# A change to a kernel

A Trainium2 kernel in raw Bass. Each change is traced through the code before it is run; then its result is given, and at the end why.

## The inputs

From the reference program:

~~~python
D_MODEL = 1024
BATCH = 1
SEQ = 256
DEPTH = 2
HEAD_DIM = 64
POOL_WINDOWS = (2, 4, 8, 16)
POOL_GROUPS = 4
POOL_GROUP_DIM = 64
POOL_WIDTH = POOL_GROUPS * POOL_GROUP_DIM
DIFF_HEADS = 4
DIFF_V_DIM = 2 * HEAD_DIM
DIFF_QK_WIDTH = DIFF_HEADS * 2 * HEAD_DIM
DIFF_WIDTH = DIFF_HEADS * DIFF_V_DIM
SB_HEADS = 4
SB_WIDTH = SB_HEADS * HEAD_DIM
FOX_HEADS = 4
FOX_WIDTH = FOX_HEADS * HEAD_DIM
N_BRANCHES = 4
BRANCH_WIDTHS = (POOL_WIDTH, DIFF_WIDTH, SB_WIDTH, FOX_WIDTH)
MIX_WIDTH = POOL_WIDTH + DIFF_WIDTH + SB_WIDTH + FOX_WIDTH
IN_SPLITS = (POOL_WIDTH,
             DIFF_QK_WIDTH, DIFF_QK_WIDTH, DIFF_WIDTH,
             SB_WIDTH, SB_WIDTH, SB_WIDTH,
             FOX_WIDTH, FOX_WIDTH, FOX_WIDTH, FOX_HEADS,
             N_BRANCHES * D_MODEL)
D_IN = sum(IN_SPLITS)
D_FF = -(-(8 * D_MODEL) // (3 * 256)) * 256
Q_BLOCK = 128
ROPE_THETA = 10000.0
NORM_EPS = 1e-6
kernel_name = 'hybrid_gated_parallel_mixers'
_drawn_inputs = setup_inputs
def setup_inputs(seed: int = 0) -> dict:
    key = jax.random.key(seed)
    ks = jax.random.split(key, 22)
    branch_row_scale = jnp.concatenate(
        [jnp.full((w,), w ** -0.5, jnp.float32) for w in BRANCH_WIDTHS])[:, None]
    return {
        'x': _normal(ks[0], (BATCH, SEQ, D_MODEL), 1.0),
        'attn_norm': 1.0 + _normal(ks[1], (DEPTH, D_MODEL), 0.02),
        'ffn_norm': 1.0 + _normal(ks[2], (DEPTH, D_MODEL), 0.02),
        'w_in': _normal(ks[3], (DEPTH, D_MODEL, D_IN), D_MODEL ** -0.5),
        'b_gate': _normal(ks[4], (DEPTH, N_BRANCHES, D_MODEL), 0.1),
        'b_forget': 3.0 + _normal(ks[5], (DEPTH, FOX_HEADS), 0.5),
        'pool_w': _normal(ks[6], (DEPTH, POOL_GROUPS, POOL_GROUP_DIM, POOL_GROUP_DIM), POOL_GROUP_DIM ** -0.5),
        'pool_scale': 1.0 + _normal(ks[7], (DEPTH, POOL_WIDTH), 0.02),
        'diff_q_norm': 1.0 + _normal(ks[8], (DEPTH, HEAD_DIM), 0.02),
        'diff_k_norm': 1.0 + _normal(ks[9], (DEPTH, HEAD_DIM), 0.02),
        'diff_subln': 1.0 + _normal(ks[10], (DEPTH, DIFF_V_DIM), 0.02),
        'lam_q1': _normal(ks[11], (DEPTH, HEAD_DIM), 0.1),
        'lam_k1': _normal(ks[12], (DEPTH, HEAD_DIM), 0.1),
        'lam_q2': _normal(ks[13], (DEPTH, HEAD_DIM), 0.1),
        'lam_k2': _normal(ks[14], (DEPTH, HEAD_DIM), 0.1),
        'fox_q_norm': 1.0 + _normal(ks[15], (DEPTH, HEAD_DIM), 0.02),
        'fox_k_norm': 1.0 + _normal(ks[16], (DEPTH, HEAD_DIM), 0.02),
        'w_branch': _normal(ks[17], (DEPTH, MIX_WIDTH, D_MODEL), 1.0) * branch_row_scale,
        'w_out': _normal(ks[18], (DEPTH, D_MODEL, D_MODEL), D_MODEL ** -0.5),
        'w_ffn_up': _normal(ks[19], (DEPTH, D_MODEL, 2 * D_FF), D_MODEL ** -0.5),
        'w_ffn_down': _normal(ks[20], (DEPTH, D_FF, D_MODEL), D_FF ** -0.5),
    }
def setup_inputs(seed=0):
    import zlib
    import numpy as np
    out = dict(_drawn_inputs(seed))
    spreads = {}
    factors = {'ffn_norm': 3.148,
     'pool_scale': 4.962,
     'diff_q_norm': 5.343,
     'diff_k_norm': 5.142,
     'diff_subln': 5.259,
     'lam_q1': 2.732,
     'lam_q2': 2.81,
     'lam_k2': 2.675,
     'fox_q_norm': 8.0,
     'fox_k_norm': 8.0}
    for name, (base, spread) in spreads.items():
        noise = np.random.default_rng([zlib.crc32(name.encode()), seed]).standard_normal(out[name].shape)
        drawn = base * np.exp(spread * noise) if base else spread * noise
        out[name] = __import__('jax').numpy.asarray(drawn.astype(out[name].dtype))
    for name, factor in factors.items():
        out[name] = (out[name] * factor).astype(out[name].dtype)
    return out
~~~

## The kernel

This version passes the check below. Parts that the changes do not touch are left out, as marked.

~~~python
import math
from contextlib import ExitStack
import numpy as np
import concourse.bass as bass
from concourse import mybir
F32 = mybir.dt.float32
F32R = mybir.dt.float32r
BF16 = mybir.dt.bfloat16
I32 = mybir.dt.int32
ALU = mybir.AluOpType
ACT = mybir.ActivationFunctionType
AX_X = mybir.AxisListType.X
# ... lines 13 to 16 left out
D = 1024
# ... lines 18 to 23 left out
OFF = dict(u=0, dq=256, dk=768, dv=1280, sq=1792, sv=2304, fk=2816, f=3328, gate=3332)
# ... lines 25 to 29 left out
ITEMS = [
    ("dq", "w_in", [(OFF["dq"], 512)], KD),
    ("ss", "w_in", [(OFF["sq"], 512)], KD),
    ("dk", "w_in", [(OFF["dk"], 512)], KD),
    ("svfq", "w_in", [(OFF["sv"], 512)], KD),
    ("fkfv", "w_in", [(OFF["fk"], 512)], KD),
    ("dv", "w_in", [(OFF["dv"], 512)], KD),
# ... lines 37 to 57 left out
        if name == ("out", 0):
            units += [(n, 0), (n, 2), (n + 1, 0), (n + 1, 2), (n, 4), (n, 6), (n + 1, 4), (n + 1, 6)]
            n += 2
        elif name == ("down", 0):
            for k in range(0, KF - 4, 2):
                units += [(n, k), (n + 1, k)]
            units += [(n, KF - 4), (n, KF - 2), (n + 1, KF - 4), (n + 1, KF - 2)]
            n += 2
        else:
            units += [(n, k) for k in item_k(n)[::2]]
            n += 1
    return units
UNITS = plan_units()
U = len(UNITS)
FIRST = {}
for _u, (_n, _k) in enumerate(UNITS):
    FIRST.setdefault(ITEMS[_n][0], _u)
LAST = {ITEMS[_n][0]: _u for _u, (_n, _k) in enumerate(UNITS)}
GROUPS = {FIRST["dq"]: 4, LAST[("out", 1)] - 3: 4, FIRST[("ffg", 0)]: 4, U - 4: 4}
RAW = 6
NPARAM = 8 * HD + 2 * P + 7
RING = 5
WARM = 48
MASKS_AT = 12
AHEAD = 4
assert (OFF["gate"] + 8 * NC, U) == (7428, 144)
G0 = FIRST[("gate", 0)]
B0 = FIRST[("branch", 0, 0)]
O0 = FIRST[("out", 0)]
F0 = FIRST[("ffg", 0)]
JOBS = [("diff", h) for h in range(4)] + [("fox", p) for p in range(2)]
def timetable(*entries):
    table = {}
    for slot, stage, *args in entries:
        table.setdefault(slot, []).append((stage, *args))
    return table
MIXING_PE = [
    (9, "tr_ss"), (14, "sb_scores", 0), (18, "sb_sums", 0), (20, "sb_out", 0), (20, "sb_scores", 1), (23, "sb_sums", 1),
    (25, "sb_out", 1), (25, "scores", "diff", 0), (30, "tr_probs", "diff", 0), (30, "scores", "diff", 1),
    (30, "pv", "diff", 0), (35, "cum"), (35, "scores", "diff", 2), (35, "tr_probs", "diff", 1), (37, "scores", "diff", 3),
    (37, "pv", "diff", 1), (37, "tr_forget"), (39, "tr_probs", "diff", 2), (42, "pv", "diff", 2), (42, "tr_probs", "diff", 3),
    (42, "scores", "fox", 0), (42, "pv", "diff", 3), (47, "tr_probs", "fox", 0), (47, "scores", "fox", 1), (47, "pool_a"),
    (47, "pv", "fox", 0), (50, "pool_b"), (52, "tr_probs", "fox", 1), (56, "pv", "fox", 1), (68, "tr_merged", 0),
    (73, "tr_merged", 1)]
_PE = [(0, "tr_norm", "attn", 0, 1)] + MIXING_PE + [(F0, "tr_norm", "ffn", 0, 1)]
_PE.sort(key=lambda e: e[0])
PE_TIMETABLE = timetable(*_PE)
BIAS_AT = [G0 + 1 + 4 * g for g in range(8)]
PE_MID = {0: [("tr_norm", "attn", 1, 0), ("tr_norm", "attn", 1, 1)],
          F0 - 4: [("tr_norm", "ffn", 0, 0)],
          F0: [("tr_norm", "ffn", 1, 0), ("tr_norm", "ffn", 1, 1)]}
PE_NEXT = ("tr_norm", "attn", 0, 0)
def stage_parts(stage, *args):
    if stage == "tr_norm":
        which, t, b = args
        return [((stage, which, t, b), "ABTO"[2 * t + b])]
    if stage == "tr_ss":
        return [((stage, t), "TO"[t]) for t in range(TT)]
    if stage in ("cum", "pool_a", "pool_b", "tr_forget"):
        return [((stage,), "T")]
    if stage in ("sb_scores", "sb_sums"):
        return [((stage, args[0]), "AB")]
    if stage == "sb_out":
        return [((stage, args[0]), "O")]
    if stage == "scores":
        kind, h = args
        return [((stage, kind, h), "AB")]
    if stage == "tr_probs":
        return [((stage, *args), "T" if args[0] == "diff" else "TO")]
    if stage == "pv":
        return [((stage, *args), "O")]
    if stage == "tr_merged":
        return [((stage, args[0], t), ("AB", "TO")[args[0]][t]) for t in range(TT)]
    raise ValueError(stage)
STAGE_EVENTS = [e for e, _ in stage_parts(*PE_NEXT)]
for _u in range(U):
    for _s in PE_TIMETABLE.get(_u, []) + PE_MID.get(_u, []):
        STAGE_EVENTS += [e for e, _ in stage_parts(*_s)]
QUAD = 32
NQUAD = P // QUAD
# ... lines 138 to 150 stand in the diff
        SPREAD_AT.setdefault(_u + AHEAD + _a, []).append((("act", _p), _a))
# ... lines 152 to 159 stand in the diff
    (42, "softmax", "fox", 0), (46, "sigmoid", 0, 0), (46, "probs_evac", "fox", 0), (48, "softmax", "fox", 1),
    (48, "pool_evac_a"), (48, "sigmoid", 0, 1), (48, "sigmoid", 1, 0), (48, "sigmoid", 1, 1), (48, "pv_evac", "fox", 0),
    (49, "pool_evac_b"), (52, "probs_evac", "fox", 1), (53, "sigmoid", 2, 1), (53, "sigmoid", 2, 0), (55, "diff_evac", 1),
    (55, "diff_evac", 0), (56, "pv_evac", "fox", 1), (60, "sigmoid", 3, 0), (61, "sigmoid", 3, 1), (69, "merged_evac", 0),
# ... lines 164 to 176 stand in the diff
    (71, "merged_evac", 1)]
def evacuations(mixing, *branches):
    norms = [(0, "residual", "down", 1, 1), (0, "gain", "attn", 1, 1),
             (0, "norm_evac", "attn", 0, 0), (0, "norm_evac", "attn", 0, 1), (0, "squares", "attn", 0),
             (1, "norm_evac", "attn", 1, 0), (1, "norm_evac", "attn", 1, 1), (1, "squares", "attn", 1)]
    ffn = [(F0 - 3, "residual", "out", 0, 0), (F0 - 3, "gain", "ffn", 0, 0),
           (F0 - 3, "residual", "out", 0, 1), (F0 - 3, "gain", "ffn", 0, 1),
           (F0 - 1, "residual", "out", 1, 0), (F0 - 1, "gain", "ffn", 1, 0),
           (F0 - 1, "norm_evac", "ffn", 0, 0),
           (F0, "residual", "out", 1, 1), (F0, "gain", "ffn", 1, 1), (F0, "norm_evac", "ffn", 0, 1), (F0, "squares", "ffn", 0),
           (F0 + 1, "norm_evac", "ffn", 1, 0), (F0 + 1, "norm_evac", "ffn", 1, 1), (F0 + 1, "squares", "ffn", 1), (F0 + 2, "norm_ffn")]
    for p in range(NPAIR):
        ffn += [(FIRST[("ffu", p)], "ff_gate", p)]
    ffn += [(FF_DONE[NPAIR], "ff_gate", NPAIR)]
    for p, u in enumerate(FF_DONE):
        ffn += [(u, "ff_up", p), (FF_TURN[p], "act_turn", p), (FF_TURN[p] + 6, "act_evac", p)]
    ffn += [(U - 3, "residual", "down", 0, 0), (U - 3, "gain", "attn", 0, 0),
            (U - 3, "residual", "down", 0, 1), (U - 3, "gain", "attn", 0, 1),
            (U - 1, "residual", "down", 1, 0), (U - 1, "gain", "attn", 1, 0)]
    return sorted(norms + mixing + list(branches) + ffn, key=lambda e: e[0])
BRANCHES = [(LAST[("branch", _j, _n)] + 1, "branch", _j, _n) for _j in range(2) for _n in range(4)]
NORM_AHEAD = ("norm_evac", "attn", 0, 0)
ACT_ORDER = evacuations(MIXING_ACT)
DVE_ORDER = evacuations(MIXING_DVE, *BRANCHES)
ACT_TIMETABLE, DVE_TIMETABLE = timetable(*ACT_ORDER), timetable(*DVE_ORDER)
def evac_events(order):
    out = []
    for _, *s in order:
        if s[0] == "norm_evac":
            out += [("norm", *s[1:])]
        elif s[0] == "pool_evac_b":
            out += [("pool", 0), ("pool", 1)]
        elif s[0] == "sb_evac":
            out += [("sb", s[1])]
        elif s[0] == "pv_evac" and s[1] == "fox":
            out += [("fox", s[2])]
        elif s[0] == "diff_evac":
            out += [("diff", s[1])]
        elif s[0] == "merged_evac":
            out += [("merged", s[1], t) for t in range(TT)]
        elif s[0] == "act_evac":
            out += [("act", s[1], t) for t in range(TT)]
    return out
def constant_blocks():
    q = np.arange(P)
    key, col = q[:, None], q[None, :]
    blocks = {}
    blocks["ident"] = np.eye(P)
    blocks["causal"] = np.where(col > key, NEG, 0.0)
    blocks["strict_neg"] = np.where(key >= col, NEG, 0.0)
    blocks["minus_upto"] = (key <= col) * -1.0
    blocks["minus_from"] = (key >= col) * -1.0
    blocks["minus_ones"] = -np.ones((P, P))
    half = HD // 2
    inv = np.float32(10000.0) ** (-np.arange(half, dtype=np.float32) / np.float32(half))
    ang = np.arange(SEQ, dtype=np.float32)[:, None] * inv[None, :]
    cos, sin = np.cos(ang), np.sin(ang)
    cc = np.concatenate([cos, cos], 1).reshape(TT, P, HD)
    ss = np.concatenate([-sin, sin], 1).reshape(TT, P, HD)
    blocks["cos"] = cc.transpose(1, 0, 2).reshape(P, -1)
    blocks["sin"] = ss.transpose(1, 0, 2).reshape(P, -1)
    lam = [0.8 - 0.6 * math.exp(-0.3 * layer) for layer in range(DEPTH)]
    blocks["lam"] = np.tile(np.array(lam), (P, 1))
    blocks["one_minus_lam"] = np.tile(1.0 - np.array(lam), (P, 1))
    src, dst = np.arange(SEQ)[:, None], np.arange(SEQ)[None, :]
    assert REACH >= P + max(POOL_WINDOWS) - 1
    for g, w in enumerate(POOL_WINDOWS):
        band = ((src <= dst) & (src > dst - w)) / np.minimum(dst + 1, w) - (src == dst)
        blocks[f"band0_{g}"] = band[0:P, 0:REACH]
        blocks[f"band1_{g}"] = band[P:, P:]
    return {n: np.ascontiguousarray(b, dtype=np.float32) for n, b in blocks.items()}
def build(nc, x, attn_norm, ffn_norm, w_in, b_gate, w_branch, w_out, w_ffn_up, w_ffn_down, consts, params, turned_x, out):
    cblocks = constant_blocks()
    ccol, ncol = {}, 0
    for name, block in cblocks.items():
        ccol[name] = (ncol, block.shape[1])
        ncol += block.shape[1]
    first_band = ccol["band0_0"][0]
    weights = {"w_in": w_in, "w_branch": w_branch, "w_out": w_out, "w_up": w_ffn_up, "w_down": w_ffn_down}
    with ExitStack() as ctx:
# ... lines 257 to 277 left out
        x_sb = sb("x_sb", [P, TT, D])
        hT = [sb("hT_hi", [P, KD, SEQ], F32R, align=LINE), sb("hT_lo", [P, KD, SEQ], F32R, align=LINE)]
        wide = sb("wide", [P, TT, 4 * D])
        con = sb("con", [P, ncol])
        masks = sb("masks", [P, 3, P], BF16)
        sums = sb("sums", [P, 2, P], F32R)
        bias = sb("bias", [P, 2, NC])
        parameters = sb("parameters", [P, NPARAM])
        gains = parameters[:, 0:4 * HD].rearrange("p (n d) -> p n d", n=4)
        lamv = parameters[:, 4 * HD:8 * HD].rearrange("p (n d) -> p n d", n=4)
        poolw = parameters[:, 8 * HD:8 * HD + 2 * P].rearrange("p (n d) -> p n d", n=2)
        b_f, psc, subln = (parameters[:, 8 * HD + 2 * P + a:8 * HD + 2 * P + b] for a, b in ((0, 4), (4, 6), (6, 7)))
        ropeA = sb("ropeA", [P, 2, TT, HD])
        ropeB = sb("ropeB", [P, 2, TT, HD])
        small = sb("small", [P, 16])
        gsub, neglam, lam_e, lam_s = small[:, 7:8], small[:, 8:9], small[:, 9:11], small[:, 11:13]
        warm = sb("warm", [P, P], BF16)
        stat = sb("stat", [P, 80])
        eps_heads = sb("eps_heads", [P, TT])
        row_max = sb("row_max", [P, 4])
        inverse = sb("inverse", [P, 4])
        y_norm = {"attn": sb("y_attn", [P, TT]), "ffn": sb("y_ffn", [P, TT])}
        ssq = sb("ssq", [P, TT, 2])
        nmx = sb("nmx", [P, 4])
        den = sb("den", [P, 4])
        fg = sb("fg", [P, 5, 8])
        mixing = ExitStack()
        oT = [sb("oT_hi", [P, 10, SEQ], F32R, mixing, LINE), sb("oT_lo", [P, 10, SEQ], F32R, mixing, LINE)]
        queries = [sb(f"queries_{part}", [P, 4, SEQ], F32R, mixing, LINE) for part in ("hi", "lo")]
        keys = [sb(f"keys_{part}", [P, 4, SEQ], F32R, mixing) for part in ("hi", "lo")]
        qT = {"dq": queries, "dk": keys, "fq": queries, "fk": keys}
        sT = keys
        sticks = ExitStack()
        softplus = [sb(f"softplus_{part}", [P, 2, 384], F32R, sticks) for part in ("hi", "lo")]
        sticks.close()
        v_d = sb("v_d", [P, TT, 512], F32, mixing)
        fox_gained = sb("fox_gained", [P, TT, 512], F32, mixing)
        foxes = {"fq": fox_gained[:, :, 0:256], "fk": fox_gained[:, :, 256:512]}
        o_d = sb("o_d", [P, TT, 4, P], F32, mixing)
        v_s = sb("v_s", [P, TT, 256], F32, mixing)
        v_f = sb("v_f", [P, TT, 256], F32, mixing)
        forget_rows = sb("forget_rows", [P, P + 16], F32, mixing)
        forget_window = {(w, t): forget_rows[:, 8 * i + 4 * t:8 * i + 4 * t + P] for i, w in enumerate(("fq", "fk")) for t in range(TT)}
        forgets = {w: forget_rows[:, 8 * i:8 * i + P].rearrange("p (h r) -> p h r", h=4)[:, :, 0:8]
                   .rearrange("p h (t f) -> p t h f", t=TT) for i, w in enumerate(("fq", "fk"))}
        forgetsT = {"fq": queries[0][:, 2, :], "fk": keys[0][:, 2, :]}
        sb1 = sb("sb1", [P, 2, 384], F32, mixing)
        sb2 = sb("sb2", [P, 2, 384], F32, mixing)
        expd = sb2
        probs_room = sb("probs_room", [P, 1152], F32, mixing)
        probs_diff = probs_room[:, 0:384]
        probs_of = {"diff": [probs_diff[:, :]], "fox": [sb1[:, 0, :], sb1[:, 1, :]]}
        probsT = probs_room[:, 384:1152].rearrange("p (i q) -> p i q", i=2)
        mixing.close()
        ffn_area = ExitStack()
        aT = [sb("aT_hi", [P, KF, SEQ], F32R, ffn_area, LINE), sb("aT_lo", [P, KF, SEQ], F32R, ffn_area, LINE)]
        ffn_area.close()
        def scratch(t, n, width=512):
            return wide[:, t, 2048 + n * 512:2048 + n * 512 + width]
        XN, TA, TB, SQ = range(4)
        def xn(which, t):
            at, width = {"dq": (2048, 512), "dk": (0, 512), "fq": (512, 256), "fk": (768, 256), "fox": (512, 512)}[which]
            return wide[:, t, at:at + width]
        pool_u = [v_s[:, t, :] for t in range(TT)]
        pooledT = foxes["fq"][:, :, :]
        first_gain = wide[:, 0, 0:KD]
        first_x = wide[:, 0, KD:KD + KD * SEQ].rearrange("p (k q) -> p k q", k=KD)
        def hn(t):
            return wide[:, t, 0:D]
        gain_row = {"ffn": wide[:, 0, D:2 * D], "attn": wide[:, 1, D:2 * D]}
        def merged(t):
            return wide[:, t, 0:D]
        def ff_tmp(t, p, width):
            return wide[:, t, 2048 + 1024 * (p % 2):2048 + 1024 * (p % 2) + width]
        def quads(words):
            return words.rearrange("p (g t k q) -> p g t k q", g=NQUAD, t=TT, k=4)
        early = (quads(wide[:, 0, D:2 * D]), quads(wide[:, 1, D:2 * D]))
        late = (quads(v_d[:, :, :].rearrange("p t d -> p (t d)")), quads(o_d[:, :, :, :].rearrange("p t h d -> p (t h d)")))
        normed_place = (quads(wide[:, 0, 0:D]), quads(wide[:, 1, 0:D]))
        unused = (quads(o_d[:, :, :, :].rearrange("p t h d -> p (t h d)")), quads(probs_room[:, 0:D]))
# ... lines 358 to 364 stand in the diff
            return part[:, blocks[0]:blocks[1], t * P:(t + 1) * P].rearrange("p k (g q) -> p k g q", g=NQUAD)
        def act_blocks(p):
            return 4 * p, 4 * p + FF_BLOCKS[p]
        def ff_act(t, p, width):
            return wide[:, t, 2560 + 1024 * (p % 2):2560 + 1024 * (p % 2) + width]
        def c(name):
            a, w = ccol[name]
            return con[:, a:a + w]
        bulk = ctx.enter_context(nc.psum_tensor("bulk", [P, 2, TT, NC], F32))
        bankAB = ctx.enter_context(nc.psum_tensor("bankAB", [P, 2, NC], F32))
        bankT = ctx.enter_context(nc.psum_tensor("bankT", [P, NC], F32))
        bankO = ctx.enter_context(nc.psum_tensor("bankO", [P, NC], F32))
        bank = {"A": bankAB[:, 0, :], "B": bankAB[:, 1, :], "T": bankT[:, :], "O": bankO[:, :]}
        y_attn, y_ffn = y_norm["attn"], y_norm["ffn"]
        def item_bank(layer, n, t):
            return bulk[:, (layer * NITEM + n) % 2, t, :]
        raw_loaded = [sem(f"raw_loaded{s}") for s in range(RAW)]
        hi_ready = signal("hi_ready", range(U))
        lo_ready = signal("lo_ready", range(U))
        unit_done = signal("unit_done", range(U))
        early_done = signal("early_done", EARLY)
        stage_done = signal("stage_done", STAGE_EVENTS, -2 * TT)
        lhs_hi = signal("lhs_hi", evac_events(ACT_ORDER), KD - 2 - 2 * TT)
        lhs_lo = signal("lhs_lo", evac_events(DVE_ORDER), KD - 2 * TT)
        warm_ready, bands_loaded = sem("warm_ready"), sem("bands_loaded")
        consts_loaded, params_loaded = sem("consts_loaded"), sem("params_loaded")
        x_loaded = [sem(f"x_loaded{t}") for t in range(TT)]
        turned_x_loaded = [sem(f"turned_x_loaded{e}") for e in range(KD // 2)]
        first_x_loaded, first_tile_hi = [sem(f"first_x_loaded{k}") for k in range(2)], sem("first_tile_hi")
        first_tile_loaded = [sem(f"first_tile_loaded{u}") for u in range(2)]
        first_tile_ready = sem("first_tile_ready")
        gain_loaded = {"attn": sem("attn_gain_loaded"), "ffn": sem("ffn_gain_loaded")}
        bias_loaded = [sem("bias_loaded0"), sem("bias_loaded1")]
        stored, last_sum = sem("stored"), sem("last_sum")
        all_but_last_done, last_columns_done = sem("all_but_last_done"), sem("last_columns_done")
        masks_ready, fills_ready = sem("masks_ready"), sem("fills_ready")
        act_step, vec_step, pool_step = sem("act_step"), sem("vec_step"), sem("pool_step")
        squares = signal("squares", [(w, t) for w in ("dq", "dk", "fq", "fk") for t in range(TT)])
        normed = signal("normed", [(w, t) for w in ("dq", "dk", "fox") for t in range(TT)])
        rotated = signal("rotated", [(w, t) for w in ("dq", "dk", "fq", "fk") for t in range(TT)])
        tables_ready = signal("tables_ready", ["rope"])
        u_ready = signal("u_ready", range(TT))
        forget_in = signal("forget_in", range(TT))
        forget_ln = signal("forget_ln", ["ln"])
        forget_out = signal("forget_out", ["softplus", "aug"])
        pooled = signal("pooled", ["pooled"])
        turned = [(w, t) for w in ("dq", "dk") for t in range(TT)] + ["fq", "fk"]
        qkT_ready = signal("qkT_ready", turned)
        forgetsT_ready = signal("forgetsT_ready", ["both"])
        qkT_hi = signal("qkT_hi", turned)
        sT_hi = signal("sT_hi", range(TT))
        ss_staged = signal("ss_staged", range(TT))
        sT_ready = signal("sT_ready", range(TT))
        sb_ln = signal("sb_ln", range(2))
        sb_sp = signal("sb_sp", range(2))
        sb_hi = signal("sb_hi", range(2))
        sb_lo = signal("sb_lo", range(2))
        sb_w = signal("sb_w", range(2))
        v_ready = signal("v_ready", [(v, t) for v in ("sv", "fv", "dv") for t in range(TT)])
        jobs = JOBS
        maxed = signal("maxed", jobs)
        exped = signal("exped", jobs)
        probs_ready = signal("probs_ready", jobs)
        probsT_ready = signal("probsT_ready", jobs)
        o_d_ready = signal("o_d_ready", range(4))
        o_sq = signal("o_sq", ["squares"])
        o_normed = signal("o_normed", ["normed"])
        lam_exp = signal("lam_exp", ["exp"])
        lam_sum = signal("lam_sum", ["sum", "lam"])
        gate_ready = signal("gate_ready", [(g, t) for g in range(8) for t in range(TT)])
        gate_open = signal("gate_open", [(n, t) for n in range(4) for t in range(TT)])
        gated = signal("gated", [(j, n, t) for j in range(2) for n in range(4) for t in range(TT)])
        summed = signal("summed", [(j, n) for j in range(2) for n in (1, 2)])
        merged_ready = signal("merged_ready", [(j, t) for j in range(2) for t in range(TT)])
        x_out = signal("x_out", [(t, j) for t in range(TT) for j in range(2)])
        x_down = signal("x_down", [(t, j) for t in range(TT) for j in range(2)])
        sumsq = {w: signal(f"sumsq_{w}", [(t, j) for t in range(TT) for j in range(2)]) for w in ("attn", "ffn")}
        hn_ready = {w: signal(f"hn_ready_{w}", [(t, j) for t in range(TT) for j in range(2)], -2 * TT if w == "attn" else 0) for w in ("attn", "ffn")}
        y_ready = {w: signal(f"y_ready_{w}", ["y"]) for w in ("attn", "ffn")}
        ff_sig = signal("ff_sig", [(p, t) for p in range(NPAIR + 1) for t in range(TT)])
        ff_gated = signal("ff_gated", [(p, t) for p in range(NPAIR + 1) for t in range(TT)])
        ff_ready = signal("ff_ready", [(p, t) for p in range(NPAIR + 1) for t in range(TT)])
        turned_stages = list(TURN_AT) + [("act", p) for p in range(NPAIR + 1)]
        spread_stages = [s for s in turned_stages if s not in BY_DRAM]
        block_turned = signal("block_turned", turned_stages)
        block_spread = signal("block_spread", spread_stages)
        rows_out = signal("rows_out", BY_DRAM)
# ... lines 452 to 474 left out
        def released_by(name, t):
            return {
                "dq": (normed, ("dq", t)), "pf": (u_ready, t), "dk": (normed, ("dk", t)), "ss": (ss_staged, t),
                "svfq": (squares, ("fq", t)), "fkfv": (squares, ("fk", t)), "dv": (v_ready, ("dv", t)),
# ... lines 479 to 484 left out
        def _(sp):
# ... lines 486 to 508 left out
            tiles = w_in[0, 2 * P:4 * P, OFF["dq"]:OFF["dq"] + NC].rearrange("(k p) n -> k p n", p=P)
# ... lines 510 to 519 left out
            for layer in range(DEPTH):
                for u in range(U):
# ... lines 522 to 541 left out
                    for stage, a in SPREAD_AT.get(u, ()):
                        turned, spread, blocks = turning(stage)
# ... lines 544 to 550 left out
                        for b in range(NQUAD):
                            sp.dma_start(spread[b * QUAD:(b + 1) * QUAD, a, :, 0:blocks, :],
                                         turned[a * QUAD:(a + 1) * QUAD, b, :, 0:blocks, :]).then_inc(block_spread, 16)
# ... lines 554 to 571 left out
        def _(pool):
# ... lines 573 to 585 left out
            for layer in range(DEPTH):
# ... lines 587 to 596 left out
                def rotate(which, t):
                    i = ("dq", "dk").index(which)
# ... lines 599 to 610 left out
                def fox_gain(which, t):
                    i = 2 + ("fq", "fk").index(which)
                    pool.wait_ge(normed, nth(normed, layer, ("fox", t)))
# ... lines 614 to 616 left out
                for which in ("dq", "dk"):
# ... lines 618 to 627 left out
                for j in range(2):
                    for n in range(1, 4):
                        for t in range(TT):
                            pool.wait_ge(gated, nth(gated, layer, (j, n, t)))
                            m = merged(t)[:, j * NC:(j + 1) * NC]
# ... lines 633 to 639 left out
        def _(act):
# ... lines 641 to 683 left out
            def qk_norm(layer, which):
                if which == "dk":
# ... lines 686 to 698 left out
            def qk_evac(layer, which):
# ... lines 700 to 721 left out
            def dv(layer):
                for t in range(TT):
                    wait_item(act, layer, "dv", t)
                    act.activation(v_d[:, t, :], item_bank(layer, ITEM_AT["dv"], t), ACT.Copy, scale=y_attn[:, t:t + 1]) \
# ... lines 726 to 731 left out
            def sb_logs(layer, pair):
# ... lines 733 to 738 left out
            def sb_split(layer, pair):
                act.wait_ge(sb_sp, nth(sb_sp, layer, pair))
                act.activation(softplus[0][:, :, :], sb2[:, :, :], ACT.Copy).then_inc(sb_hi, 1)
            def sb_weights(layer, pair):
                act.wait_ge(stage_done, nth(stage_done, layer, ("sb_sums", pair)))
                act.activation(sb1[:, :, :], bankAB[:, :, 0:384], ACT.Exp).then_inc(sb_w, 1)
            def sb_evac(layer, pair):
                act.wait_ge(stage_done, nth(stage_done, layer, ("sb_out", pair)))
                lhs_part(layer, ("sb", pair), oT[0][:, 6 + pair, :], bank["O"][:, 0:SEQ])
            def svfq(layer):
                act.wait_ge(normed, nth(normed, layer, ("dk", 1)))
                fox_staged(layer, "fq", "svfq", 256, v_s)
            def fkfv(layer):
                fox_staged(layer, "fk", "fkfv", 0, v_f)
            def fox_evac(layer, which):
                wait_spread(act, layer, "fox")
                at = 2 * ("fq", "fk").index(which)
                for t in range(TT):
                    last = act.activation(by_quads(qT[which][0], (0, 2), t), spread_columns("fox", t, (at, at + 2)), ACT.Copy)
# ... lines 758 to 762 left out
            def softmax(layer, kind, h):
# ... lines 764 to 772 left out
            def probs_evac(layer, kind, h):
                act.wait_ge(stage_done, nth(stage_done, layer, ("tr_probs", kind, h)))
                ins = act.activation(probsT[:, 0, :], bank["T"][:, 0:384], ACT.Copy)
                if kind == "fox":
                    ins = act.activation(probsT[:, 1, :], bank["O"][:, 0:384], ACT.Copy)
                ins.then_inc(probsT_ready, 1)
            def pv_evac(layer, kind, h):
                if kind == "fox":
                    act.wait_ge(stage_done, nth(stage_done, layer, ("pv", kind, h)))
                    lhs_part(layer, ("fox", h), oT[0][:, 8 + h, :], bank["O"][:, 0:SEQ])
            def diff_evac(layer, t):
                wait_spread(act, layer, "diff")
                lhs_part(layer, ("diff", t), by_quads(oT[0], (2, 6), t), spread_columns("diff", t, (0, 4)), gsub)
# ... lines 786 to 789 left out
            def merged_evac(layer, j):
                for t in range(TT):
                    act.wait_ge(stage_done, nth(stage_done, layer, ("tr_merged", j, t)))
                    lhs_part(layer, ("merged", j, t), hT[0][:, 4 * j:4 * j + 4, t * P:(t + 1) * P],
# ... lines 794 to 810 left out
            stages = dict(residual=nothing, gain=nothing, squares=row_squares, norm_ffn=nothing, norm_evac=norm_evac,
                          qk_norm=qk_norm, lambda_sums=lambda_sums, lambdas=nothing, pf=pf, sb_split=sb_split, maxima=nothing,
                          sb_mask=nothing, fox_norm=nothing,
                          fox_forget=fox_forget, qk_evac=qk_evac, cum_evac=nothing, pool_evac_a=pool_evac_a,
                          pool_evac_b=pool_evac_b, ss=ss, ss_evac=ss_evac, sb_logs=sb_logs, svfq=svfq,
                          sb_weights=sb_weights, sb_evac=sb_evac, forget_evac=forget_evac, fox_evac=fox_evac, fkfv=fkfv, dv=dv,
                          softmax=softmax, probs_evac=probs_evac, pv_evac=pv_evac, diff_norm=nothing,
                          diff_evac=diff_evac, gate=nothing, sigmoid=sigmoid, branch=nothing,
                          merged_evac=merged_evac, ff_gate=ff_gate, ff_up=nothing, turn=nothing, act_turn=nothing, act_evac=act_evac)
# ... lines 820 to 822 left out
            act.dma_start(raw[:, 0, 0, :], w_in[0, 0:P, OFF["dq"]:OFF["dq"] + NC]).then_inc(first_tile_loaded[0], 16)
            act.dma_start(raw[:, 0, 1, :], w_in[0, P:2 * P, OFF["dq"]:OFF["dq"] + NC]).then_inc(raw_loaded[0], 16)
# ... lines 825 to 838 left out
            for g in range(DEPTH * U):
                layer, u = divmod(g, U)
                for stage, *args in ACT_TIMETABLE.get(u, ()):
# ... lines 842 to 856 left out
        def _(vec):
# ... lines 858 to 922 left out
            def head_sums(layer, which):
                for t in range(TT):
                    vec.wait_ge(squares, nth(squares, layer, ("fk" if which == "fox" else which, t)))
# ... lines 926 to 934 left out
            def head_norm(layer, which):
                heads, n = 8, TT * 8
                if which != "dq":
# ... lines 938 to 943 left out
                rsqrt(n + TT if which == "dq" else n)
                for t in range(TT):
                    src = xn("fox", t) if which == "fox" else item_bank(layer, ITEM_AT[which], t)
# ... lines 947 to 949 left out
                if which == "dq":
                    vec.tensor_copy(y_attn[:, :], y_[:, n:n + TT]).then_inc(y_ready["attn"], 1)
                    vec.wait_ge(y_ready["attn"], nth(y_ready["attn"], layer, "y"))
            def qk_norm(layer, which):
                head_norm(layer, which)
            def fox_norm(layer):
                head_norm(layer, "fox")
# ... lines 957 to 998 left out
            def sb_mask(layer, pair):
# ... lines 1000 to 1002 left out
            def sb_split(layer, pair):
# ... lines 1004 to 1006 left out
            def qk_evac(layer, which):
# ... lines 1008 to 1011 left out
            def fox_evac(layer, which):
                vec.wait_ge(qkT_hi, nth(qkT_hi, layer, which))
                at = 2 * ("fq", "fk").index(which)
                for t in range(TT):
                    high, low = (by_quads(part, (0, 2), t) for part in qT[which])
                    last = vec.tensor_tensor(low, spread_columns("fox", t, (at, at + 2)), high.bitcast(F32), ALU.subtract)
# ... lines 1018 to 1027 left out
            def sb_evac(layer, pair):
                lhs_rest(layer, ("sb", pair), oT[1][:, 6 + pair, :], bank["O"][:, 0:SEQ], oT[0][:, 6 + pair, :])
            def maxima(layer, kind, h):
# ... lines 1031 to 1036 left out
            def softmax(layer, kind, h):
# ... lines 1038 to 1044 left out
                if kind == "diff":
# ... lines 1046 to 1055 left out
                else:
                    for i in range(2):
                        vec.tensor_scalar(probs_of["fox"][i][:, 0:256], expd[:, i, 0:256], r[:, i:i + 1], None, ALU.mult)
                        last = vec.tensor_scalar(probs_of["fox"][i][:, 256:384], expd[:, i, 256:384],
                                                 r[:, 2 + i:3 + i], None, ALU.mult)
                last.then_inc(probs_ready, 1)
            def pv_evac(layer, kind, h):
                if kind == "diff":
# ... lines 1064 to 1066 left out
                else:
                    lhs_rest(layer, ("fox", h), oT[1][:, 8 + h, :], bank["O"][:, 0:SEQ], oT[0][:, 8 + h, :])
# ... lines 1069 to 1081 left out
            def diff_evac(layer, t):
                vec.wait_ge(lhs_hi, nth(lhs_hi, layer, ("diff", t)))
                src = spread_columns("diff", t, (0, 4))
# ... lines 1085 to 1106 left out
            def merged_evac(layer, j):
                for t in range(TT):
                    lhs_rest(layer, ("merged", j, t), hT[1][:, 4 * j:4 * j + 4, t * P:(t + 1) * P],
# ... lines 1110 to 1126 left out
            def turn_blocks(layer, stage, ready, event, source):
                vec.wait_ge(ready, nth(ready, layer, event))
                turned, _, blocks = turning(stage)
                for t in range(TT):
                    last = vec.transpose(turned[:, :, t, 0:blocks, :].rearrange("p g k q -> p k g q"),
                                         source(t).rearrange("p (k g q) -> p k g q", g=NQUAD, q=QUAD))
                last.then_inc(block_turned, 1)
            def turn(layer, stage):
                if stage == "dq":
                    turn_blocks(layer, stage, *(rotated, ("dq", 1)), lambda t: xn("dq", t))
                elif stage == "dk":
                    turn_blocks(layer, stage, *(rotated, ("dk", 1)), lambda t: xn("dk", t))
                elif stage == "fox":
                    turn_blocks(layer, stage, *(rotated, ("fk", 1)), lambda t: fox_gained[:, t, :])
                elif stage == "diff":
# ... lines 1142 to 1150 left out
            stages = dict(qk_sums=qk_sums, row_mean=row_mean, residual=residual, gain=gain, squares=nothing, norm_ffn=norm_ffn, norm_evac=norm_evac,
                          qk_norm=qk_norm, lambda_sums=lambda_sums, lambdas=lambdas, pf=pf_items, sb_split=sb_split, maxima=maxima,
                          fox_forget=fox_forget, qk_evac=qk_evac, cum_evac=cum_evac, pool_evac_a=nothing,
                          pool_evac_b=pool_evac_b, ss=nothing, ss_evac=ss_evac, sb_logs=nothing, svfq=nothing,
                          sb_mask=sb_mask, fox_norm=fox_norm,
                          sb_weights=nothing, sb_evac=sb_evac, forget_evac=nothing, fox_evac=fox_evac, fkfv=nothing, dv=nothing,
                          softmax=softmax, probs_evac=nothing, pv_evac=pv_evac, diff_norm=diff_norm,
                          diff_evac=diff_evac, gate=gate, sigmoid=nothing, branch=branch,
                          merged_evac=merged_evac, ff_gate=ff_gate, ff_up=ff_up, turn=turn, act_turn=act_turn, act_evac=act_evac)
# ... lines 1160 to 1176 left out
            for g in range(DEPTH * U):
                layer, u = divmod(g, U)
                if g == FIRST["dk"]:
# ... lines 1180 to 1186 left out
                for stage, *args in DVE_TIMETABLE.get(u, ()):
# ... lines 1188 to 1205 left out
        def _(pe):
# ... lines 1207 to 1308 left out
            def scores(layer, kind, h):
                pe.wait_ge(masks_ready, 1)
                q, k = ("dq", "dk") if kind == "diff" else ("fq", "fk")
                for event in (("dq", 1), ("dk", 1)) if kind == "diff" else ("fq", "fk"):
                    pe.wait_ge(qkT_ready, nth(qkT_ready, layer, event))
                if kind == "fox":
# ... lines 1315 to 1321 left out
                if kind == "fox":
# ... lines 1323 to 1335 left out
            def tr_probs(layer, kind, h):
                pe.wait_ge(probs_ready, nth(probs_ready, layer, (kind, h)))
                banks = "T" if kind == "diff" else "TO"
# ... lines 1339 to 1343 left out
            def pv(layer, kind, h):
                pe.wait_ge(probsT_ready, nth(probsT_ready, layer, (kind, h)))
                if kind == "diff":
                    pe.wait_ge(v_ready, nth(v_ready, layer, ("dv", 1)))
# ... lines 1348 to 1353 left out
                else:
                    pe.wait_ge(v_ready, nth(v_ready, layer, ("fv", 1)))
                    take("O", lhs_lo, layer, ("fox", h))
# ... lines 1357 to 1363 left out
            def tr_merged(layer, j):
                for t in range(TT):
                    pe.wait_ge(merged_ready, nth(merged_ready, layer, (j, t)))
                    name = ("AB", "TO")[j][t]
                    take(name, lhs_lo, layer, ("merged", j, t))
                    for k in range(4):
                        ins = pe.transpose(bank[name][:, k * P:(k + 1) * P], merged(t)[:, (4 * j + k) * P:(4 * j + k + 1) * P], identity)
# ... lines 1371 to 1374 left out
            def lhs_of(name, k, t):
                kind = name if isinstance(name, str) else name[0]
                if kind == "branch":
                    event = (("pool", k) if k < 2 else ("diff", t) if k < 6 else ("sb", k - 6) if k < 8 else ("fox", k - 8))
# ... lines 1379 to 1381 left out
                if kind == "out":
                    return hT, ("merged", k // 4, t)
# ... lines 1384 to 1468 left out
            for layer in range(DEPTH):
                u = 0 if layer else GROUPS[0]
                while u < U:
                    if layer == 0 and u == FIRST["dk"]:
                        pe.wait_ge(consts_loaded, 16)
                    for stage, *args in PE_TIMETABLE.get(u, ()):
                        stages[stage](layer, *args)
                    size = GROUPS.get(u, 1)
# ... lines 1477 to 1479 left out
                    else:
# ... lines 1481 to 1484 left out
                        for stage, *args in PE_MID.get(u, ()):
# ... lines 1486 to 1547 left out
~~~

## The check

Each version is built for the chip and then run in the instruction-level simulator with its race detector on. The run must end, and the outputs must be finite and agree with the reference within bounds. A version can fail by a data race, a semaphore race, a deadlock, NaN or inf, wrong values, a read of memory that it has not written, or a refusal by the build. The simulator fills memory that was never written with NaN and refuses most reads of bytes that still belong to an earlier tile.

## Change 1, to the kernel above

~~~diff
--- before.py
+++ after.py
@@ -138,13 +138,13 @@
 FF_BLOCKS = [4] * NPAIR + [2]
 FF_DONE = [FIRST[("ffu", _p)] + 4 for _p in range(NPAIR)] + [LAST["fflast"] + 1]
 FF_TURN = [_u + 1 for _u in FF_DONE[:-1]] + [FF_DONE[-1] + 4]
-TURN_AT = {"dq": 13, "dk": 19, "fox": 33, "diff": 48}
+TURN_AT = {"dq": 14, "dk": 19, "fox": 33, "diff": 48}
 SPREAD_AT = {}
 BY_DRAM = ('dq', 'dk', 'fox', 'diff')
-for _s in ('dk', 'fox', 'diff'):
+for _s in ('fox', 'diff'):
     for _a, _way in enumerate(("out", "back")):
         SPREAD_AT.setdefault(TURN_AT[_s] + AHEAD + _a, []).append((_s, _way))
-for _s in ('dq',):
+for _s in ('dq', 'dk'):
     SPREAD_AT.setdefault(TURN_AT[_s] + AHEAD, []).extend([(_s, "out"), (_s, "back")])
 for _p, _u in enumerate(FF_TURN):
     for _a in range(NQUAD):
@@ -152,8 +152,8 @@
 EARLY = [name for g, size in GROUPS.items() for name, last in LAST.items() if g <= last < g + size]
 MIXING_ACT = [
     (4, "qk_norm", "dq"), (8, "ss"), (10, "ss_evac"), (11, "lambda_sums"), (14, "qk_norm", "dk"), (14, "sb_logs", 0),
-    (14, "sb_split", 0), (16, "sb_weights", 0), (19, "svfq"), (19, "qk_evac", "dq"), (20, "sb_logs", 1), (21, "sb_split", 1),
-    (21, "sb_evac", 0), (21, "fkfv"), (22, "sb_weights", 1), (24, "qk_evac", "dk"), (25, "sb_evac", 1), (25, "dv"),
+    (14, "sb_split", 0), (16, "sb_weights", 0), (19, "svfq"), (20, "sb_logs", 1), (21, "sb_split", 1), (21, "sb_evac", 0),
+    (21, "fkfv"), (22, "sb_weights", 1), (22, "qk_evac", "dq"), (24, "qk_evac", "dk"), (25, "sb_evac", 1), (25, "dv"),
     (27, "softmax", "diff", 0), (29, "probs_evac", "diff", 0), (30, "pf"), (30, "fox_forget"), (32, "softmax", "diff", 1),
     (36, "softmax", "diff", 2), (37, "probs_evac", "diff", 1), (37, "forget_evac"), (38, "softmax", "diff", 3),
     (38, "probs_evac", "diff", 2), (39, "fox_evac", "fq"), (39, "fox_evac", "fk"), (41, "probs_evac", "diff", 3),
@@ -164,13 +164,13 @@
     (72, "merged_evac", 1)]
 MIXING_DVE = [
     (3, "qk_sums", "dq"), (5, "row_mean"), (5, "qk_norm", "dq"), (7, "lambda_sums"), (7, "ss_evac"), (10, "lambdas"),
-    (13, "turn", "dq"), (14, "qk_norm", "dk"), (14, "sb_mask", 0), (14, "sb_split", 0), (19, "qk_evac", "dq"),
-    (19, "turn", "dk"), (20, "sb_mask", 1), (20, "sb_split", 1), (22, "sb_evac", 0), (24, "qk_evac", "dk"), (25, "sb_evac", 1),
+    (14, "qk_norm", "dk"), (14, "turn", "dq"), (14, "sb_mask", 0), (14, "sb_split", 0), (19, "turn", "dk"), (20, "sb_mask", 1),
+    (20, "sb_split", 1), (22, "sb_evac", 0), (22, "qk_evac", "dq"), (24, "qk_evac", "dk"), (25, "sb_evac", 1),
     (25, "maxima", "diff", 0), (27, "softmax", "diff", 0), (29, "pf"), (29, "fox_norm"), (29, "fox_forget"),
     (30, "maxima", "diff", 1), (30, "pv_evac", "diff", 0), (32, "softmax", "diff", 1), (32, "gate", 0), (32, "cum_evac"),
     (33, "maxima", "diff", 2), (33, "turn", "fox"), (36, "gate", 1), (37, "softmax", "diff", 2), (37, "maxima", "diff", 3),
     (37, "pv_evac", "diff", 1), (39, "softmax", "diff", 3), (39, "fox_evac", "fq"), (39, "fox_evac", "fk"), (40, "gate", 2),
-    (41, "maxima", "fox", 0), (41, "softmax", "fox", 0), (42, "pv_evac", "diff", 2), (42, "pv_evac", "diff", 3),
+    (41, "pv_evac", "diff", 2), (41, "maxima", "fox", 0), (41, "softmax", "fox", 0), (42, "pv_evac", "diff", 3),
     (44, "gate", 3), (47, "maxima", "fox", 1), (48, "diff_norm"), (48, "pv_evac", "fox", 0), (48, "turn", "diff"),
     (49, "softmax", "fox", 1), (49, "gate", 4), (49, "pool_evac_b"), (52, "gate", 5), (55, "diff_evac", 1),
     (55, "diff_evac", 0), (56, "gate", 6), (57, "pv_evac", "fox", 1), (60, "gate", 7), (69, "merged_evac", 0),
@@ -358,7 +358,7 @@
         def turning(stage):
             kind = stage if isinstance(stage, str) else stage[0]
             blocks = FF_BLOCKS[stage[1]] if kind == "act" else 4
-            return (*{"act": normed_place, "dq": unused, "dk": unused, "diff": late, "merged": late}.get(kind, early), blocks)
+            return (*{"act": normed_place, "dq": unused, "diff": late, "merged": late}.get(kind, early), blocks)
         def spread_columns(stage, t, blocks):
             return turning(stage)[1][:, :, t, blocks[0]:blocks[1], :].rearrange("p g k q -> p k g q")
         def by_quads(part, blocks, t):
~~~

### Trace

1. Hunks, in order.
 - `TURN_AT["dq"]` goes from 13 to 14, which moves dq's SP slot from 17 to 18. dk's "back" joins its "out" in SP slot 23 (it was slot 24).
 - `MIXING_ACT`: `qk_evac dq` moves from 19 to the end of 22, behind `sb_weights 1`.
 - `MIXING_DVE`: `qk_norm dk` now precedes `turn dq` (both 14). `qk_evac dq` moves from 19 to 22, so `turn dk` (19) precedes it. `pv_evac diff 2` moves from 42 to 41, ahead of `maxima fox 0`.
 - `turning`: dk leaves `unused` (o_d, probs_room) for the default `early` (wide[:,0,1024:2048], wide[:,1,1024:2048]).

2. Event order against the signals. `turned_stages` begins dq, dk, fox, diff, and DVE turns them at 14, 19, 33, 48. `rows_out` follows `BY_DRAM` = dq, dk, fox, diff; SP reaches them at 18, 23, 37, 52. `qkT_hi` lists dq, dk, fq, fk; ACT makes them at 22, 24, 39, 39. DVE raises `qkT_ready` at the same slots. `o_d_ready` stays 0, 1, 2, 3 (30, 37, 41, 42). The relative order of `lhs_hi` and `lhs_lo` events is unchanged, since `qk_evac` and diff `pv_evac` add none. All counts line up.

3. Does dq's room survive until slot 22? dq's turned rows are o_d and its spread is probs_room words 0:1024. dk formerly used the same two areas, so `turn dk` at 19 ahead of `qk_evac dq` at 22 would have overwritten them. The last hunk takes dk out of them. The next writers are softmax diff 0 (27), `probs_evac` (29) and `pv_evac diff 0` (30). They lie downstream of `scores`, which executes `pe.wait_ge(qkT_ready, ...)` for ("dq",1). That event comes from DVE's evacuation after ACT's, so both readers have finished.

4. Is `early` free at slot 19? Known users of wide columns 1024:2048 are `first_x` (words 16:2064 of t=0, start of layer 0), the two gain rows, the gates and fox's turn.
 - ACT uses of `first_x` lie early in ACT's stream. DVE's `qk_norm dk` at 14 depends through `squares` on ACT's slot 14, and the ACT queue is strict FIFO.
 - The attention gain is read by DVE at slot 0 of layer 1, in its own queue. The spread DMA into wide[:,1] follows `block_turned` from DVE slot 19.
 - The ffn gain's readers start at F0-3; its load line is left out. Fox already uses both halves from slot 33 to 39, later than dk does.
 - The gate stages start at 32, after dk's evacuation at 24.
 - Source `xn("dk")` is 0:512, and fox staging is 512:1024. Rotation and squares scratch, by `scratch`, starts at 2048. Nothing overlaps.

5. dk followed by fox in the same two areas. `turn fox` at DVE 33 writes wide[:,0,1024:2048], which dk's "out" DMA read. DVE's `qk_evac dk` at 24 follows ACT's through `qkT_hi`, as the printed `fox_evac` does with `wait_ge(qkT_hi, ...)`; ACT's follows the landed spread, and that follows "out". Fox's spread destination, wide[:,1,1024:2048], was read by both engines' dk evacuations. DVE's is earlier in its queue than `turn fox`, ACT's is behind `qkT_hi`, and SP waits for the turn. Ordered, if the left-out `qk_evac` bodies have that form.

6. Does `qk_norm dk` ahead of `turn dq` make a cycle? `turn dq` waits for `rotated ("dq",1)` from Pool, whose loop `for which in ("dq", "dk")` takes dq first and needs `normed dq` from DVE slot 5. `qk_norm dk` needs the dk item (units 8 to 11) and ACT's slot 14 squares. ACT's slot 14 does not need dq's turn to produce those squares. It writes columns 0:512, and dq's source lies at 2048:2560. No cycle.

7. DVE at slot 22 now waits for ACT's `qk_evac dq`, which sits behind `sb_weights 1`. That waits for `sb_sums 1`, PE slot 23, so PE must have completed units through 22. Can DVE be holding the lo part of unit 22 back? The DVE loop's split lines are left out. The original gives a measure: `maxima fox 0` at DVE 41 waits for `scores fox 0` at PE 42, also one slot ahead, so splits for slot u must precede its stages. `sb_sums 1` itself needs DVE's `sb_split 1` at 20, which is earlier. Units 20 to 23 are dv, whose bank parity is svfq's, released by `squares ("fq", t)` from ACT 19. `sb_evac 0` at DVE 22 needs ACT 21. The chain ends.

8. SP. At 18 it waits for DVE slot 14, and at 23 for DVE slot 19; each is four slots behind, inside `RAW = 6`. The two ways of dk in one slot add only a wait for its own "out" DMA. ACT 22 waits for dq's spread, issued at SP 18, before SP can block at 23. No loop.

9. `pv_evac diff 2` at 41. PE 42 issues `pv diff 2` first, before `tr_probs diff 3` and `scores fox 0`, and DVE already waited for the latter at 41. `pv diff 2` needs bank O from `pv_evac diff 1` (37) and `probsT_ready` from ACT 38. The move only frees bank O earlier for `pv diff 3`.

10. One ordering is lost. Formerly DVE's `turn dk` followed `qk_evac dq`, hence the landing of dq's "back". Now SP may reach dk's DMAs without that knowledge. If the DRAM rows or the return semaphore were common to the stages, dk's "out" could race with dq's "back", or dk's increments could fill dq's count; the Trainium skill's DMA page warns of two in-flight DMAs sharing one semaphore. `block_spread` excludes `BY_DRAM` stages, and the DRAM buffer, the return signal and lines 544 to 550 are left out. SBUF areas are disjoint, and "out" has its own wait before "back". This stays open and cannot be laid to a printed line.

11. Operands. The transposes write a quads view of 1024 words, the same shape as before, and the subtractions in `qk_evac` start at partition 0 in both inputs. No allocation grows.

12. Weighing. No printed line yields a certain fault. The riskiest new access is dk's spread into wide[:,1,1024:2048] with dq's return still unevacuated; the `turning` line closes it by keeping dq in `unused`. The remaining doubt is the hidden DRAM return path, possibly a data or semaphore race if shared. The forecast is a pass, with that reservation.

Verdict before the run: it passes the check (chance of passing: 66 in 100).

### Result

The version passed the check.

## Why change 1 passed

A near version failed with a data race:

~~~text
RaceCondition: Single-core race (core 0)
WRITE(o_d) without proper synchronization with prior op READ(o_d) that updates rows_out to 16, but this WRITE only waited on rows_out >= 0. The prior op is SDMA packets on HWDGE queue of SP (qSPDynamicHW) engines 0,1,2,3,4,5,6,7,8,9,10,11,12,13,14,15 (#36 on engine 0).
Prior Instruction I-109 :  SP DMACopy wait:S[block_turned]>=1 out=[dt.float32@rows_dq_set:[[1024, 128], [1, 1024]]] in=[dt.float32@o_d_set:[[1024, 128], [1, 1024]]] queue=qSPDynamicHW mode=Copy oob_is_err=True cce_op=AluOpType.bypass single_packet=False ant_dge_precooked=True  update:S[rows_out]+=16
[cut]
~~~

From that version to this one:

~~~diff
--- before.py
+++ after.py
@@ -359,5 +359,5 @@
             kind = stage if isinstance(stage, str) else stage[0]
             blocks = FF_BLOCKS[stage[1]] if kind == "act" else 4
-            return (*{"act": normed_place, "dq": unused, "dk": unused, "diff": late, "merged": late}.get(kind, early), blocks)
+            return (*{"act": normed_place, "dq": unused, "diff": late, "merged": late}.get(kind, early), blocks)
         def spread_columns(stage, t, blocks):
             return turning(stage)[1][:, :, t, blocks[0]:blocks[1], :].rearrange("p g k q -> p k g q")
~~~

The easiest place to break is dq's staging room. Change 1 moves DVE's `(22, "qk_evac", "dq")` behind `(19, "turn", "dk")`. Before it, DVE evacuated dq first, and that evacuation could come only after dq's rows had gone out and returned, so `turn dk` could safely reuse `o_d` and `probs_room`.

With that order gone, the line that keeps the version right is `"dq": unused, "diff": late` without a `"dk": unused` entry. dk then falls to `early`, in `wide`, and cannot touch dq's rows.

The near version kept `"dk": unused`. Its message shows I-109, an SP copy from `o_d` to `rows_dq`, as the earlier reader, and a WRITE of `o_d` that had waited only for `rows_out >= 0`, not 16. The writer is not named; it is likely DVE's transpose for `turn dk`.

The deciding rule is the message's: a write must be ordered after the DMA that reads the same bytes. The DMA page supplies the reason, that a DMA's full semaphore count shows that all its data has landed, and a partial count does not. In the passing version the next printed writers of dq's room come after `scores` waits on `qkT_ready`.

On a chip. No chip run of this version is shown, and a pass in the simulator leaves that open.

The trace in hindsight. Step 3 decided it: it foresaw that `turn dk` ahead of `qk_evac dq` would overwrite dq's room if dk stayed in `unused`.

Step 4 is false in one number: "words 16:2064 of t=0". `first_x` is `wide[:, 0, KD:KD + KD * SEQ]`; with KD = 8 it covers 8:2056. The overlap with columns 1024:2048 and the conclusion stand.

Steps 3, 5, 7 and 10 rested partly on left-out lines: the `qk_evac` bodies, the DVE split lines and the DRAM return path. The pass shows no race there in the simulator. On step 10's doubt, the name `rows_dq` in the message suggests a DRAM buffer per stage; the return signal remains unprinted.

To carry over. When a timetable change moves the evacuation of one staged operand behind the turn of the next, check whether both still share a staging buffer, and which wait orders the new write after the outgoing DMA's read.
